# Hand-over from the attention phase to the output-projection phase on the scalar engine, where attention scratch shares memory with the transposed activations

A Trainium2 kernel in raw Bass, reviewed for correctness before it was run.

## The reference

~~~python
import jax, jax.numpy as jnp
from jax import lax
import numpy as np
D_MODEL = 1024
BATCH = 1
SEQ = 512
DEPTH = 1
DEC_BATCH = 1
DEC_SEQ = 512
PAST_LEN = 128
D_MIX = D_MODEL
ATT_HEADS = 8
Q_LORA = 256
KV_LORA = 128
NOPE_DIM = 64
ROPE_DIM = 32
V_DIM = 64
QK_DIM = NOPE_DIM + ROPE_DIM
ATT_WIDTH = ATT_HEADS * V_DIM
HG_HEADS = 4
HG_KEY = 128
HG_VAL = 128
HG_KW = HG_HEADS * HG_KEY
HG_WIDTH = HG_HEADS * HG_VAL
D_FF = 4 * D_MODEL
PLE_DIM = 256
Q_BLOCK = 128
CHUNK = 64
ROPE_THETA = 10000.0
EPS = 1e-6
IN_SIZES = (Q_LORA, KV_LORA, ROPE_DIM, HG_KW, HG_KW, HG_KW, HG_WIDTH, HG_WIDTH)
IN_COLS = sum(IN_SIZES)
IN_SPLITS = tuple(int(s) for s in np.cumsum(IN_SIZES)[:-1])
kernel_name = 'hymba_mla_hgrn2_bidir_encoder'
def rmsnorm(x, gain):
    xf = x.astype(jnp.float32)
    xf = xf * lax.rsqrt(jnp.mean(xf * xf, axis=-1, keepdims=True) + EPS)
    return (xf * gain.astype(jnp.float32)).astype(x.dtype)
def rope_tables(seq_len):
    inv = 1.0 / (ROPE_THETA ** (jnp.arange(0, ROPE_DIM, 2, dtype=jnp.float32) / ROPE_DIM))
    ang = jnp.arange(seq_len, dtype=jnp.float32)[:, None] * inv[None, :]
    return jnp.cos(ang), jnp.sin(ang)
def apply_rope(x, cos, sin):
    c = cos[None, :, None, :].astype(x.dtype)
    s = sin[None, :, None, :].astype(x.dtype)
    x1, x2 = x[..., :ROPE_DIM // 2], x[..., ROPE_DIM // 2:]
    return jnp.concatenate([x1 * c - x2 * s, x2 * c + x1 * s], axis=-1)
def mla(cq, ckv, kr, q_norm, w_uq, kv_norm, w_ukv, cos, sin):
    B, S, _ = cq.shape
    q = (rmsnorm(cq, q_norm) @ w_uq).reshape(B, S, ATT_HEADS, QK_DIM)
    q = jnp.concatenate([q[..., :NOPE_DIM], apply_rope(q[..., NOPE_DIM:], cos, sin)], axis=-1)
    q = q * jnp.asarray(QK_DIM ** -0.5, q.dtype)
    kv = (rmsnorm(ckv, kv_norm) @ w_ukv).reshape(B, S, ATT_HEADS, NOPE_DIM + V_DIM)
    k_nope, v = kv[..., :NOPE_DIM], kv[..., NOPE_DIM:]
    k_rope = apply_rope(kr[:, :, None, :], cos, sin)
    k = jnp.concatenate([k_nope, jnp.broadcast_to(k_rope, (B, S, ATT_HEADS, ROPE_DIM))], axis=-1)
    nb = S // Q_BLOCK
    qb = q.reshape(B, nb, Q_BLOCK, ATT_HEADS, QK_DIM).transpose(1, 0, 2, 3, 4)
    def block(qblk):
        s = jnp.einsum('bqhd,bkhd->bhqk', qblk, k, preferred_element_type=jnp.float32)
        p = jax.nn.softmax(s, axis=-1).astype(v.dtype)
        return jnp.einsum('bhqk,bkhd->bqhd', p, v)
    o = lax.map(block, qb)
    return o.transpose(1, 0, 2, 3, 4).reshape(B, S, ATT_WIDTH)
def hgrn_direction(q, f_pre, v, lb):
    B, S, H, K = q.shape
    V = v.shape[-1]
    nc = S // CHUNK
    lbh = lb.astype(jnp.float32).reshape(H, K)
    f = lbh + (1.0 - lbh) * jax.nn.sigmoid(f_pre.astype(jnp.float32))
    logf = jnp.log(f)
    kk = 1.0 - f
    def to_chunks(t):
        return t.astype(jnp.float32).reshape(B, nc, CHUNK, H, t.shape[-1]).transpose(1, 0, 3, 2, 4)
    xs = (to_chunks(q), to_chunks(kk), to_chunks(v), to_chunks(logf))
    mask = jnp.tril(jnp.ones((CHUNK, CHUNK), dtype=bool))[:, :, None]
    def step(state, inp):
        qc, kc, vc, gc = inp
        b = jnp.cumsum(gc, axis=2)
        diff = jnp.where(mask, b[:, :, :, None, :] - b[:, :, None, :, :], -jnp.inf)
        scores = jnp.sum(qc[:, :, :, None, :] * kc[:, :, None, :, :] * jnp.exp(diff), axis=-1)
        o = (jnp.einsum('bhts,bhsv->bhtv', scores, vc)
             + jnp.einsum('bhtk,bhkv->bhtv', qc * jnp.exp(b), state))
        b_last = b[:, :, -1:, :]
        state = (jnp.exp(b_last[:, :, 0, :])[..., None] * state
                 + jnp.einsum('bhsk,bhsv->bhkv', kc * jnp.exp(b_last - b), vc))
        return state, o
    s0 = jnp.zeros((B, H, K, V), jnp.float32)
    _, o = lax.scan(step, s0, xs)
    return o.transpose(1, 0, 3, 2, 4).reshape(B, S, H, V)
def hgrn2(hq, hf_fwd, hf_bwd, hi, hg, lb_fwd, lb_bwd, out_norm):
    B, S, _ = hq.shape
    q = jax.nn.silu(hq).reshape(B, S, HG_HEADS, HG_KEY)
    v = hi.reshape(B, S, HG_HEADS, HG_VAL)
    ff = hf_fwd.reshape(B, S, HG_HEADS, HG_KEY)
    fb = hf_bwd.reshape(B, S, HG_HEADS, HG_KEY)
    rev = lambda t: jnp.flip(t, axis=1)
    o = hgrn_direction(q, ff, v, lb_fwd) + rev(hgrn_direction(rev(q), rev(fb), rev(v), lb_bwd))
    o = rmsnorm(o, out_norm.reshape(HG_HEADS, HG_VAL)).astype(hq.dtype)
    return o.reshape(B, S, HG_WIDTH) * jax.nn.silu(hg)
def trunk(x, p, lbs, norm_mix_pre, w_in, q_norm, w_uq, kv_norm, w_ukv, att_out_norm, hg_out_norm,
          w_o, norm_mix_post, norm_mlp_pre, w_up, w_down, norm_mlp_post, w_ple, w_ple_gate, norm_ple):
    S = x.shape[1]
    cos, sin = rope_tables(S)
    for i in range(DEPTH):
        h = rmsnorm(x, norm_mix_pre[i])
        z = h @ w_in[i]
        cq, ckv, kr, hq, hff, hfb, hi, hg = jnp.split(z, IN_SPLITS, axis=-1)
        a = rmsnorm(mla(cq, ckv, kr, q_norm[i], w_uq[i], kv_norm[i], w_ukv[i], cos, sin), att_out_norm[i])
        r = hgrn2(hq, hff, hfb, hi, hg, lbs[0, i], lbs[1, i], hg_out_norm[i])
        mix = jnp.concatenate([a, r], axis=-1) @ w_o[i]
        x = x + rmsnorm(mix, norm_mix_post[i])
        h = rmsnorm(x, norm_mlp_pre[i])
        m = jnp.square(jax.nn.relu(h @ w_up[i])) @ w_down[i]
        x = x + rmsnorm(m, norm_mlp_post[i])
        e = p[i] @ w_ple[i]
        gate = jax.nn.sigmoid(x @ w_ple_gate[i])
        x = x + rmsnorm(e * gate, norm_ple[i])
    return x
def setup_inputs(seed: int = 0) -> dict:
    key = jax.random.key(seed)
    ks = jax.random.split(key, 22)
    f32 = jnp.float32
    def nrm(k, shape, scale):
        return jax.random.normal(k, shape, f32) * scale
    def gain(k, shape):
        return 1.0 + 0.01 * jax.random.normal(k, shape, f32)
    return {
        'x_prompt': nrm(ks[0], (BATCH, SEQ, D_MODEL), 1.0),
        'x_sample': nrm(ks[1], (DEC_BATCH, DEC_SEQ, D_MODEL), 1.0),
        'p_prompt': nrm(ks[2], (DEPTH, BATCH, SEQ, PLE_DIM), 1.0),
        'p_sample': nrm(ks[3], (DEPTH, DEC_BATCH, DEC_SEQ, PLE_DIM), 1.0),
        'norm_mix_pre': gain(ks[4], (DEPTH, D_MODEL)),
        'w_in': nrm(ks[5], (DEPTH, D_MODEL, IN_COLS), D_MODEL ** -0.5),
        'q_norm': gain(ks[6], (DEPTH, Q_LORA)),
        'w_uq': nrm(ks[7], (DEPTH, Q_LORA, ATT_HEADS * QK_DIM), Q_LORA ** -0.5),
        'kv_norm': gain(ks[8], (DEPTH, KV_LORA)),
        'w_ukv': nrm(ks[9], (DEPTH, KV_LORA, ATT_HEADS * (NOPE_DIM + V_DIM)), KV_LORA ** -0.5),
        'att_out_norm': gain(ks[10], (DEPTH, ATT_WIDTH)),
        'hg_lb': nrm(ks[11], (2, DEPTH, HG_KW), 0.5),
        'hg_out_norm': gain(ks[12], (DEPTH, HG_WIDTH)),
        'w_o': nrm(ks[13], (DEPTH, D_MIX, D_MODEL), D_MIX ** -0.5),
        'norm_mix_post': gain(ks[14], (DEPTH, D_MODEL)),
        'norm_mlp_pre': gain(ks[15], (DEPTH, D_MODEL)),
        'w_up': nrm(ks[16], (DEPTH, D_MODEL, D_FF), D_MODEL ** -0.5),
        'w_down': nrm(ks[17], (DEPTH, D_FF, D_MODEL), D_FF ** -0.5),
        'norm_mlp_post': gain(ks[18], (DEPTH, D_MODEL)),
        'w_ple': nrm(ks[19], (DEPTH, PLE_DIM, D_MODEL), PLE_DIM ** -0.5),
        'w_ple_gate': nrm(ks[20], (DEPTH, D_MODEL, D_MODEL), D_MODEL ** -0.5),
        'norm_ple': gain(ks[21], (DEPTH, D_MODEL)),
    }
def reference(x_prompt, x_sample, p_prompt, p_sample, norm_mix_pre, w_in, q_norm, w_uq, kv_norm, w_ukv,
              att_out_norm, hg_lb, hg_out_norm, w_o, norm_mix_post, norm_mlp_pre, w_up, w_down,
              norm_mlp_post, w_ple, w_ple_gate, norm_ple):
    lbs = jnp.cumsum(jax.nn.softmax(hg_lb.astype(jnp.float32), axis=1), axis=1)
    lbs = lbs - lbs[:, :1]
    y_prompt = trunk(x_prompt, p_prompt, lbs, norm_mix_pre, w_in, q_norm, w_uq, kv_norm, w_ukv,
                     att_out_norm, hg_out_norm, w_o, norm_mix_post, norm_mlp_pre, w_up, w_down,
                     norm_mlp_post, w_ple, w_ple_gate, norm_ple)
    y_sample = trunk(x_sample, p_sample, lbs, norm_mix_pre, w_in, q_norm, w_uq, kv_norm, w_ukv,
                     att_out_norm, hg_out_norm, w_o, norm_mix_post, norm_mlp_pre, w_up, w_down,
                     norm_mlp_post, w_ple, w_ple_gate, norm_ple)
    return (y_prompt, y_sample)
_drawn_inputs = setup_inputs
def setup_inputs(seed=0):
    import zlib
    import numpy as np
    out = dict(_drawn_inputs(seed))
    spreads = {}
    factors = {'norm_mix_pre': 5.705,
     'q_norm': 22.994,
     'kv_norm': 18.524,
     'att_out_norm': 200.0,
     'hg_out_norm': 40.702,
     'norm_mix_post': 38.855,
     'norm_mlp_pre': 139.894,
     'norm_mlp_post': 189.742,
     'norm_ple': 200.0}
    for name, (base, spread) in spreads.items():
        noise = np.random.default_rng([zlib.crc32(name.encode()), seed]).standard_normal(out[name].shape)
        drawn = base * np.exp(spread * noise) if base else spread * noise
        out[name] = __import__('jax').numpy.asarray(drawn.astype(out[name].dtype))
    for name, factor in factors.items():
        out[name] = (out[name] * factor).astype(out[name].dtype)
    return out
~~~

## The kernel before

This version failed with a data race:

~~~text
RaceCondition: Single-core race (core 0)
WRITE(a_high_95) without proper synchronization with prior op WRITE(square_att_125) which is Activation instruction #358, but this WRITE is only synchronized with Activation instructions through #357.
Prior Instruction I-1734 : ACT Activation wait:S[y_squared6]>=7 out=[dt.float32@square_att_125_set:[[512, 128], [1, 512]], dt.float32@y_stat0_102_set+7:[[8, 128], [1, 1]]] in=[dt.float32@hg_vg_set+3584:[[8192, 128], [1, 512]], 0, 1, 0] func=ActivationFunctionType.Square  update:S[y_squared6]++1
Current Instruction I-1743 : ACT Activation wait:S[y_done]>=11 out=[dt.float32r@a_high_95_set+6144:[[8192, 128], [512, 4], [1, 128]]] in=[dt.float32@ps_set+2560:[[4096, 128], [1, 512]], 0, 1, 0] func=ActivationFunctionType.Copy  update:S[y_a_high]++1
~~~

Parts that the change does not touch are left out, as marked.

~~~python
from contextlib import ExitStack
import numpy as np
import concourse.bass as bass
from concourse import mybir
F32 = mybir.dt.float32
F32R = mybir.dt.float32r
I32 = mybir.dt.int32
U8 = mybir.dt.uint8
ALU = mybir.AluOpType
ACT = mybir.ActivationFunctionType
AX = mybir.AxisListType
P = 128
BANK = 512
BANKS = 8
SEQ = 512
T = 1024
TT = T // P
D = 1024
KD = D // P
FF = 4 * D
Q_LORA, KV_LORA, ROPE, NOPE, VD = 256, 128, 32, 64, 64
QK = NOPE + ROPE
AH = 8
HH = 4
HK = 128
LATENT = Q_LORA + KV_LORA + ROPE
PLE = 256
EPS = 1e-6
CHUNKS = SEQ // P
LEVELS = 7
RAW = 4
SPLIT = 2
TRIP = 4
# ... lines 34 to 37 left out
def trunk_kernel(nc, x, p, norm_mix_pre, w_in, w_uq, w_ukv, att_out_norm, hg_lb, hg_out_norm,
                 w_o, norm_mix_post, norm_mlp_pre, w_up, w_down, norm_mlp_post, w_ple, w_ple_gate, norm_ple,
                 rope_cos, rope_sin, latent_gain, y):
    with ExitStack() as top:
        def sem(ctx, name):
            return ctx.enter_context(nc.semaphore(name))
        def sb(ctx, name, shape, dt=F32, side="left"):
            return ctx.enter_context(nc.sbuf_tensor(name, shape, dt, side=side))
        def row(v):
            return v[0:1, :].to_broadcast([P, v.shape[1]]) if v.shape[0] == 1 else v
        ps = top.enter_context(nc.psum_tensor("ps", [P, BANKS, BANK], F32))
# ... lines 49 to 78 left out
        JOBS_DVE, JOBS_ACT = 4 + 16 + 4, 16 + 4
        def front_of():
# ... lines 81 to 96 left out
            XTILES, XPAIRS, XAHEAD = len(tiles_x), 3, 2
            SIGMOIDS = [unit for unit in units if unit[0] in ("q", "f", "b", "hg")]
# ... lines 99 to 897 left out
        def back_of():
# ... lines 899 to 909 left out
            TILES = len(tiles_of)
            RING, AHEAD = 4, 2
# ... lines 912 to 917 left out
                if kind == "up8":
                    return [4 * (q % 2) + q // 2 for q in range(8)]
                if kind == "dn8":
                    return list(range(8))
                if kind == "dn4":
                    return [4 * (h == 0 and n == 1) + i for i in range(4)]
                return [4 * (kind == "gate") + i for i in range(4)]
            D3, G00, G01 = seg_at["dn4", 7, 1, 1], seg_at["gate", 0, 0, 0], seg_at["gate", 0, 0, 1]
            before = {(0, 1): [(0, 4)], (0, 2): [(0, 5)], (0, 3): [(0, 6)], (0, 4): [(0, 7)],
                      (2, 4): [(1, 0)], (2, 6): [(1, 1)], (3, 1): [(1, 2)], (3, 3): [(1, 3)],
                      (4, 4): [(1, 4)], (4, 5): [(1, 5)], (4, 7): [(1, 6)], (5, 0): [(1, 7)],
                      (D3, 1): [(2, 0)], (D3, 2): [(2, 1)], (D3, 3): [(2, 2)], (G00, 0): [(2, 3)],
                      (G00, 4): [(2, 4)], (G00, 6): [(2, 5)], (G01, 0): [(2, 6)], (G01, 2): [(2, 7)],
                      (G01, 5): [(3, n) for n in range(4)]}
            turn_bank = [[6, 6, 6, 6, 4, 6, 4, 6], [4, 6, 0, 2, 4, 6, 4, 6], [4, 6, 4, 6, 0, 2, 0, 2]]
            steps = [("turn", 0, t) for t in range(4)]
            for s, seg in enumerate(segs):
                for k in range(depth[seg[0]]):
                    steps += [("turn", stage, t) for stage, t in before.get((s, k), [])] + [("mm", s, k)]
            done_at, count = {}, 0
            for kind, a, b in steps:
                if kind == "turn":
                    for part in range(2 if a < 3 else 1):
                        count += 1
                        done_at["turn", a, b, part] = count
                else:
                    for i in range(len(banks_of(a)) if b == depth[segs[a][0]] - 1 else 1):
                        count += 1
                        done_at["bank", a, b, i] = count
                    done_at["tile", first[a] + b] = count
            def weight_of(n):
                s, k = tiles_of[n]
                kind, f, h, half = segs[s]
                cols = slice(half * BANK, (half + 1) * BANK)
                if kind == "wo":
                    return w_o[k * P:(k + 1) * P, cols]
                if kind in ("up4", "up8"):
                    return w_up[k * P:(k + 1) * P, f * BANK:(f + 1) * BANK]
                if kind in ("dn8", "dn4"):
                    return w_down[f * BANK + k * P:f * BANK + (k + 1) * P, cols]
                if kind == "gate":
                    return w_ple_gate[k * P:(k + 1) * P, cols]
                return w_ple[k * P:(k + 1) * P, cols]
            KB, KP, RELUS, SQUARES = 4, 2, 4, 2
            QT, HW = SEQ // P, AH * VD
            STEPS = TT * AH
            total = at("total", [P, TT, D], F32, total_at_byte)
            a_high = at("a_high", [P, 2, KD, BANK], F32R, a_at)
            a_low = at("a_low", [P, 2, KD, BANK], F32R, a_at + 32768)
            x_res = at("x_res", [P, TT, D], F32, x_at)
            hid_high = at("hid_high", [P, KB, T], F32R, hid_at)
            hid_low = at("hid_low", [P, KB, T], F32R, hid_at + 16384)
            wy_low = at("wy_low", [P, PAIRS, BANK], F32R, wy_low_at)
            wy_high = at("wy_high", [P, PAIRS, BANK], F32R, pair_at_byte)
            stat = [at(f"y_stat{i}", [P, TT], F32, stat_at + 32 * i) for i in range(20)]
            (ssq6, mean6, rstd6, ssq7a, ssq7b, sum7, rstd7, ssq7x, mean7x, rstd7x, ssq8, mean8, rstd8, ssq9a, ssq9b, sum9,
             rstd9) = stat[:17]
            prob = at("prob", [P, 2, SEQ], F32, a_at + 16384)
            prob_t = at("prob_t", [P, 2, QT, P], F32, a_at + 20480)
            square_hg = at("square_hg", [P, SEQ], F32, a_at + 24576)
            square_att = at("square_att", [P, SEQ], F32, a_at + 26624)
            top_neg = at("top_neg", [P, 2], F32, stat_at + 640)
            prob_sum = at("prob_sum", [P, 2, AH], F32, stat_at + 672)
            prob_inv = at("prob_inv", [P, 2, AH], F32, stat_at + 736)
            hg_ssq, hg_mean, hg_rstd = (at(n, [P, TT * HH], F32, stat_at + 800 + 128 * i)
                                        for i, n in enumerate(("hg_ssq", "hg_mean", "hg_rstd")))
            att_out = hg_vg[:, 0, :, :]
            att_gain = gain[:, HH * HK:]
            h_tile = [at(f"h_tile{i}", [P, D], F32, recur_at_byte + 4096 * i) for i in range(2)]
            gain_post = at("gain_post", [P, D], F32, recur_at_byte + 8192)
            gain_pre = at("gain_pre", [P, D], F32, recur_at_byte + 12288)
            gain_mlp = at("gain_mlp", [P, D], F32, recur_at_byte)
            gain_ple = at("gain_ple", [P, D], F32, recur_at_byte + 4096)
            relu = at("relu", [P, RELUS, BANK], F32, recur_at_byte + 8192)
            square = at("square_hid", [P, SQUARES, BANK], F32, gain_at_byte)
            junk = at("junk_y", [P, D], F32, gain_at_byte)
            p_tile = at("p_tile", [P, TT, PLE], F32, recur_at_byte + 8192)
            p_high = at("p_high", [P, KP, T], F32R, hid_at)
            p_low = at("p_low", [P, KP, T], F32R, hid_at + 8192)
            gate = at("gate", [P, 2, 4, BANK], F32, hid_at + 16384)
            root = float(D) ** 0.5
            (s_full, top_made, p_made, pt_full, pt_dve, pt_act, pv_done, inverted, o_read, hg_squared, hg_summed, hg_mean_made,
             hg_rstd_made, hg_scaled, hg_gated, hg_done) = (
                 sem(top, "p5_" + n) for n in (
                     "s_full", "top_made", "p_made", "pt_full", "pt_dve", "pt_act", "pv_done", "inverted", "o_read",
                     "hg_squared", "hg_summed", "hg_mean", "hg_rstd", "hg_scaled", "hg_gated", "hg_done"))
            loaded = [sem(top, f"y_w_loaded{i}") for i in range(RING)]
            (high_made, low_made, done, x_loaded, post_in, pre_in, mlp_in, ple_in, p_in, squared6, mean6_made,
             rstd6_made, scaled6, a_high_made, a_split, squared7, evicted, sum7_made, rstd7_made, added7, squared7x,
             mean7x_made, rstd7x_made, tile7_made, relu_act, relu_dve, hid_high_made, hid_squared, hid_made, summed) = (
                 sem(top, "y_" + n) for n in (
                     "w_high", "w_low", "done", "x_in", "post_in", "pre_in", "mlp_in", "ple_in", "p_in",
                     "squared6", "mean6", "rstd6", "scaled6", "a_high", "a_split", "squared7", "evicted", "sum7",
                     "rstd7", "added7", "squared7x", "mean7x", "rstd7x", "tile7", "relu_act", "relu_dve", "hid_high", "hid_squared",
                     "hid", "summed"))
            (squared8, mean8_made, rstd8_made, scaled8, added8, p_high_made, p_split, gate_made, product, squared9,
             sum9_made, rstd9_made, scaled9, added9, stored) = (
                 sem(top, "y_" + n) for n in ("squared8", "mean8", "rstd8", "scaled8", "added8", "p_high", "p_split",
                                            "gate", "product", "squared9", "sum9", "rstd9", "scaled9", "added9",
                                            "stored"))
            def high(act, n):
                if n >= TILES:
                    return
                act.wait_ge(loaded[n % RING], 16 * (n // RING + 1))
                if n >= PAIRS:
                    act.wait_ge(done, done_at["tile", n - PAIRS])
                act.activation(wy_high[:, n % PAIRS, :], w_raw[:, n % RING, :], ACT.Copy).then_inc(high_made, 1)
            def turned(act, stage, t):
                for part in range(2):
                    act.wait_ge(done, done_at["turn", stage, t, part])
                    act.activation(a_high[:, t // 4, 4 * part:4 * part + 4, t % 4 * P:(t % 4 + 1) * P],
                                   ps[:, turn_bank[stage][t] + part, :].rearrange("p (k t) -> p k t", k=4),
                                   ACT.Copy).then_inc(a_high_made, 1)
            def low(pool, n):
                if n >= TILES:
                    return
                pool.wait_ge(high_made, n + 1)
                pool.tensor_tensor(wy_low[:, n % PAIRS, :], w_raw[:, n % RING, :],
                                   wy_high[:, n % PAIRS, :].bitcast(F32), ALU.subtract).then_inc(low_made, 1)
            def low_of(dve, stage, t):
                for part in range(2):
                    dve.wait_ge(a_high_made, (8 * stage + t) * 2 + part + 1)
                    here = (slice(None), t // 4, slice(4 * part, 4 * part + 4), slice(t % 4 * P, (t % 4 + 1) * P))
                    dve.tensor_tensor(a_low[here],
                                      ps[:, turn_bank[stage][t] + part, :].rearrange("p (k t) -> p k t", k=4),
                                      a_high[here].bitcast(F32), ALU.subtract).then_inc(a_split, 1)
            def turn(pe, stage, t):
                bank = turn_bank[stage][t] if stage < 3 else t
                if stage == 0:
                    pe.wait_ge(scaled6, t + 1)
                    pe.wait_ge(hg_done, t + 1)
                    if t == 4:
                        pe.wait_ge(o_read, TT)
                    if t in (1, 2, 3, 5):
                        pe.wait_ge(a_split, 2 * (4 if t == 5 else t))
                    elif t in (6, 7):
                        pe.wait_ge(a_split, 2 * (t - 2) + 2)
                elif stage == 1:
                    pe.wait_ge(tile7_made, t + 1)
                    if t < 2:
                        pe.wait_ge(evicted, 4 + 2 * t + 2)
                    elif t < 6:
                        pe.wait_ge(evicted, 8 + 2 * (t - 2) + 2)
                    else:
                        pe.wait_ge(a_split, 16 + 2 * (t - 2) + 2)
                elif stage == 2:
                    pe.wait_ge(added8, t + 1)
                    if t in (0, 1):
                        pe.wait_ge(summed, 112 + 4 + 2 * t + 2)
                    elif t in (4, 5):
                        pe.wait_ge(summed, 112 + 12 + 2 * (t - 4) + 2)
                    else:
                        pe.wait_ge(a_split, 32 + 2 * (t - 2) + 2)
                else:
                    pe.wait_ge(p_in, 16)
                    pe.wait_ge(a_split, 48)
                    for i in range(4):
                        last = pe.transpose(ps[:, bank, i * P:(i + 1) * P],
                                            p_tile[:, 4 * (t % 2) + i, t // 2 * P:(t // 2 + 1) * P], ident[:, :])
                    last.then_inc(done, 1)
                    return
                for part in range(2):
                    for i in range(4):
                        c0 = (4 * part + i) * P
                        if stage == 0:
                            src = recur[:, t, i, :] if part else att_out[:, t, c0:c0 + P]
                        else:
                            src = h_tile[t % 2][:, c0:c0 + P] if stage == 1 else x_res[:, t, c0:c0 + P]
                        last = pe.transpose(ps[:, bank + part, i * P:(i + 1) * P], src, ident[:, :])
                    last.then_inc(done, 1)
            def act_attention(act):
                for s in range(STEPS + 3):
                    t, h = s // AH, s % AH
                    if s < STEPS:
                        act.wait_ge(top_made, s + 1)
                        if s >= 2:
                            act.wait_ge(pt_full, s - 1)
                        if h == 0 and t >= 2:
                            act.wait_ge(o_read, t - 1)
                        act.activation(prob[:, s % 2, :], ps[:, s % 2, :], ACT.Exp, bias=top_neg[:, s % 2:s % 2 + 1],
                                       accum_out=prob_sum[:, t % 2, h:h + 1]).then_inc(p_made, 1)
                    r = s - 1
                    if r % 2 and 0 < r < STEPS:
                        act.wait_ge(pt_full, r + 1)
                        if r >= 2:
                            act.wait_ge(pv_done, r - 1)
                        act.activation(prob_t[:, 1, :, :].rearrange("p k q -> p (k q)"), ps[:, 3, :],
                                       ACT.Copy).then_inc(pt_act, 1)
                    if h == 2 and t < TT:
                        if t:
                            act.wait_ge(hg_summed, t)
                        act.activation(square_hg[:, :], recur[:, t, :, :].rearrange("p h v -> p (h v)"),
                                       ACT.Square).then_inc(hg_squared, 1)
                    if h == 3 and 1 <= t < TT:
                        norm_square(act, t - 1)
                    if h == 4 and 2 <= t < 6:
                        turned(act, 0, t - 2)
                    if s in (STEPS - 4, STEPS - 2):
                        high(act, (s - STEPS + 4) // 2)
                norm_square(act, TT - 1)
            def norm_square(act, t):
                act.wait_ge(o_read, t + 1)
                if t:
                    act.wait_ge(squared6, t)
                act.activation(square_att[:, :], att_out[:, t, :], ACT.Square, accum_out=ssq6[:, t:t + 1]).then_inc(squared6, 1)
            def pool_attention(pool):
                def norm_root(t):
                    pool.wait_ge(mean6_made, t + 1)
                    pool.tensor_tensor(rstd6[:, t:t + 1], mean6[:, t:t + 1], minus_half[:, 0:1], ALU.pow).then_inc(rstd6_made, 1)
                for t in range(TT):
                    cols = slice(t * HH, (t + 1) * HH)
                    pool.wait_ge(hg_mean_made, t + 1)
                    pool.tensor_tensor(hg_rstd[:, cols], hg_mean[:, cols], minus_half[:, 0:HH], ALU.pow).then_inc(hg_rstd_made, 1)
                    if t:
                        norm_root(t - 1)
                low(pool, 0)
                low(pool, 1)
                norm_root(TT - 1)
            def dve_attention(dve):
                def read_outputs(t):
                    dve.wait_ge(pv_done, (t + 1) * AH)
                    dve.reciprocal(prob_inv[:, t % 2, :], prob_sum[:, t % 2, :]).then_inc(inverted, 1)
                    dve.wait_ge(inverted, t + 1)
                    dve.tensor_tensor(att_out[:, t, :].rearrange("p (h v) -> p h v", v=VD),
                                      ps[:, 4 + t % 2, :].rearrange("p (h v) -> p h v", v=VD),
                                      prob_inv[:, t % 2, :].unsqueeze(2).broadcast_to([P, AH, VD]),
                                      ALU.mult).then_inc(o_read, 1)
                def norm_mean(t):
                    dve.wait_ge(squared6, t + 1)
                    dve.tensor_scalar(mean6[:, t:t + 1], ssq6[:, t:t + 1], 1.0 / HW, EPS, ALU.mult, ALU.add).then_inc(mean6_made, 1)
                def norm_scale(t):
                    dve.wait_ge(rstd6_made, t + 1)
                    dve.scalar_tensor_tensor(out=att_out[:, t, :], in0=att_out[:, t, :], scalar=rstd6[:, t:t + 1],
                                             in1=att_gain, op0=ALU.mult, op1=ALU.mult).then_inc(scaled6, 1)
                def hgrn_norm(t, part):
                    tile = recur[:, t, :, :]
                    cols = slice(t * HH, (t + 1) * HH)
                    if part == 0:
                        dve.wait_ge(hg_squared, t + 1)
                        dve.tensor_reduce(hg_ssq[:, cols], square_hg[:, :].rearrange("p (h v) -> p h v", h=HH), AX.X,
                                          ALU.add).then_inc(hg_summed, 1)
                        dve.wait_ge(hg_summed, t + 1)
                        dve.tensor_scalar(hg_mean[:, cols], hg_ssq[:, cols], 1.0 / HK, EPS, ALU.mult,
                                          ALU.add).then_inc(hg_mean_made, 1)
                    if part == 1:
                        dve.wait_ge(hg_rstd_made, t + 1)
                        dve.tensor_tensor(tile, tile, hg_rstd[:, cols].unsqueeze(2).broadcast_to([P, HH, HK]),
                                          ALU.mult).then_inc(hg_scaled, 1)
                    if part == 2:
                        dve.wait_ge(hg_scaled, t + 1)
                        dve.tensor_tensor(tile, tile, hg_vg[:, 1, t, :].rearrange("p (h v) -> p h v", h=HH),
                                          ALU.mult).then_inc(hg_gated, 1)
                    if part == 3:
                        dve.wait_ge(hg_gated, t + 1)
                        dve.tensor_tensor(tile, tile, gain[:, 0:HH * HK].rearrange("p (h v) -> p h v", h=HH),
                                          ALU.mult).then_inc(hg_done, 1)
                dve.wait_ge(gains_in, 32)
                for s in range(STEPS + 2):
                    t, h = s // AH, s % AH
                    if s < STEPS:
                        dve.wait_ge(s_full, s + 1)
                        if s >= 2:
                            dve.wait_ge(p_made, s - 1)
                        dve.tensor_reduce(top_neg[:, s % 2:s % 2 + 1], ps[:, s % 2, :], AX.X, ALU.max,
                                          negate=True).then_inc(top_made, 1)
                    r = s - 1
                    if r % 2 == 0 and 0 <= r < STEPS:
                        dve.wait_ge(pt_full, r + 1)
                        if r >= 2:
                            dve.wait_ge(pv_done, r - 1)
                        dve.tensor_copy(prob_t[:, 0, :, :].rearrange("p k q -> p (k q)"), ps[:, 2, :]).then_inc(pt_dve, 1)
                    if t < TT:
                        if h in (3, 5, 6, 7):
                            hgrn_norm(t, (3, 5, 6, 7).index(h))
                        if t and h == 2:
                            read_outputs(t - 1)
                        if t and h == 4:
                            norm_mean(t - 1)
                        if t and h == 7:
                            norm_scale(t - 1)
                        if 2 <= t < 6 and h == 5:
                            low_of(dve, 0, t - 2)
                read_outputs(TT - 1)
                norm_mean(TT - 1)
                norm_scale(TT - 1)
            def pe_attention(pe):
                pe.wait_ge(job_dve, JOBS_DVE)
                pe.wait_ge(job_act, JOBS_ACT)
                pe.wait_ge(placed, 16 * 9)
                for s in range(STEPS + 2):
                    t, h = s // AH, s % AH
                    if s < STEPS:
                        if s >= 2:
                            pe.wait_ge(p_made, s - 1)
                        pe.matmul(ps[:, s % 2, :], q_t[:, h, t * P:(t + 1) * P],
                                  k_t4[:, h, t // QT * SEQ:(t // QT + 1) * SEQ], start=True, stop=True).then_inc(s_full, 1)
                    if 1 <= s <= STEPS:
                        r = s - 1
                        pe.wait_ge(p_made, r + 1)
                        if r >= 2:
                            pe.wait_ge(pt_act if r % 2 else pt_dve, r // 2)
                        for k in range(QT):
                            last = pe.transpose(ps[:, 2 + r % 2, k * P:(k + 1) * P], prob[:, r % 2, k * P:(k + 1) * P],
                                                ident[:, :])
                        last.then_inc(pt_full, 1)
                    if s >= 2:
                        r = s - 2
                        tr, hr = r // AH, r % AH
                        if hr == 0 and tr >= 2:
                            pe.wait_ge(o_read, tr - 1)
                        pe.wait_ge(pt_act if r % 2 else pt_dve, r // 2 + 1)
                        for k in range(QT):
                            last = pe.matmul(ps[:, 4 + tr % 2, hr * VD:(hr + 1) * VD], prob_t[:, r % 2, k, :],
                                             v_att[:, tr // QT * QT + k, hr * VD:(hr + 1) * VD], start=k == 0, stop=k == QT - 1)
                        last.then_inc(pv_done, 1)
                    if h == 3 and 2 <= t < 6:
                        turn(pe, 0, t - 2)
            def sp_tail(sp):
                def load(n):
                    if n >= RING:
                        sp.wait_ge(low_made, n - RING + 1)
                    sp.dma_start(w_raw[:, n % RING, :], weight_of(n)).then_inc(loaded[n % RING], 16)
                for n in range(TILES):
                    load(n)
                    if n == 4:
                        sp.wait_ge(s_full, STEPS)
                    if 4 <= n < 4 + TT:
                        t = n - 4
                        sp.dma_start(x_res[:, t, :], x[t * P:(t + 1) * P, :]).then_inc(x_loaded, 16)
                    if n == first[0] + 7:
                        sp.wait_ge(done, done_at["turn", 0, 7, 1])
                        sp.dma_start(gain_post[:, :], row(norm_mix_post)).then_inc(post_in, 16)
                        sp.dma_start(gain_pre[:, :], row(norm_mlp_pre)).then_inc(pre_in, 16)
                    if n == first[seg_at["dn8", 0, 0, 0]]:
                        sp.wait_ge(done, done_at["turn", 1, 7, 1])
                        sp.dma_start(gain_mlp[:, :], row(norm_mlp_post)).then_inc(mlp_in, 16)
                        sp.dma_start(gain_ple[:, :], row(norm_ple)).then_inc(ple_in, 16)
                    if n == first[D3]:
                        sp.wait_ge(hid_made, 64)
                        sp.dma_start(p_tile[:, :, :], p.rearrange("(i p) d -> p i d", p=P)).then_inc(p_in, 16)
                for t in range(TT):
                    sp.wait_ge(added9, t + 1)
                    sp.dma_start(y[t * P:(t + 1) * P, :], x_res[:, t, :]).then_inc(stored, 16)
                sp.wait_ge(stored, 16 * TT)
            def act_tail(act):
                def mixed(h, n):
                    s = seg_at["wo", 0, h, n]
                    if h:
                        act.wait_ge(squared7x, 4)
                    for i in range(4):
                        if squared_so_far[0]:
                            act.wait_ge(squared7, squared_so_far[0])
                        act.wait_ge(done, done_at["bank", s, 7, i])
                        act.activation(junk[:, 0:BANK], ps[:, banks_of(s)[i], :], ACT.Square,
                                       accum_out=(ssq7a, ssq7b)[n][:, 4 * h + i:4 * h + i + 1]).then_inc(squared7, 1)
                        squared_so_far[0] += 1
                squared_so_far = [0]
                def squares7x(t):
                    act.wait_ge(squared7, squared_so_far[0])
                    if t:
                        act.wait_ge(squared7x, t)
                    act.wait_ge(added7, t + 1)
                    act.activation(junk[:, :], x_res[:, t, :], ACT.Square,
                                   accum_out=ssq7x[:, t:t + 1]).then_inc(squared7x, 1)
                def relu_of(s, q, n):
                    act.wait_ge(done, done_at["bank", s, 7, q])
                    if n >= RELUS:
                        act.wait_ge(hid_squared, n - RELUS + 1)
                        act.wait_ge(hid_high_made, n - RELUS + 1)
                    act.activation(relu[:, n % RELUS, :], ps[:, banks_of(s)[q], :], ACT.Relu).then_inc(relu_act, 1)
                def hid_high_of(s, q, n):
                    kind, f, h, _ = segs[s]
                    m, half = (q, h) if kind == "up4" else (q // 2, q % 2)
                    act.wait_ge(relu_dve if n % 2 else relu_act, n // 2 + 1)
                    act.activation(hid_high[:, m, half * BANK:(half + 1) * BANK], relu[:, n % RELUS, :],
                                   ACT.Square).then_inc(hid_high_made, 1)
                def hidden(s, q, n):
                    relu_of(s, q, n)
                    if q:
                        hid_high_of(s, q - 1, n - 1)
                    hid_high_of(s, q, n)
                def squares8(t):
                    if t:
                        act.wait_ge(squared8, t)
                    act.wait_ge(summed, 112 + 8 * (t // 4) + 4 + t % 4 + 1)
                    act.activation(junk[:, :], total[:, t, :], ACT.Square,
                                   accum_out=ssq8[:, t:t + 1]).then_inc(squared8, 1)
                def gates(h, n):
                    s = seg_at["gate", 0, h, n]
                    for i in range(4):
                        act.wait_ge(done, done_at["bank", s, 7, i])
                        if h:
                            act.wait_ge(product, 4 * n + i + 1)
                        act.activation(gate[:, n, i, :], ps[:, banks_of(s)[i], :], ACT.Sigmoid).then_inc(gate_made, 1)
                def squares9(h, n):
                    for i in range(4):
                        c9 = 8 * h + 4 * n + i
                        if c9:
                            act.wait_ge(squared9, c9)
                        act.wait_ge(product, c9 + 1)
                        act.activation(junk[:, 0:BANK], total[:, 4 * h + i, n * BANK:(n + 1) * BANK], ACT.Square,
# ... lines 1319 to 1726 left out
INPUTS = ['x', 'p', 'norm_mix_pre', 'w_in', 'w_uq', 'w_ukv', 'att_out_norm', 'hg_lb',
          'hg_out_norm', 'w_o', 'norm_mix_post', 'norm_mlp_pre', 'w_up', 'w_down', 'norm_mlp_post', 'w_ple',
          'w_ple_gate', 'norm_ple', 'rope_cos', 'rope_sin', 'latent_gain']
def rope_tables():
# ... lines 1731 to 1733 left out
    return (np.ascontiguousarray(np.tile(np.concatenate([cos, cos]), (P // ROPE, 1))),
            np.ascontiguousarray(np.tile(np.concatenate([-sin, sin]), (P // ROPE, 1))))
# ... lines 1736 to 1748 left out
def kernel(**inputs):
# ... lines 1750 to 1753 left out
    args = [nc.dram_tensor(f"in_{n}", arrays[f"in_{n}"].shape, mybir.dt.from_np(arrays[f"in_{n}"].dtype),
                           kind="ExternalInput").ap() for n in INPUTS]
    y = nc.dram_tensor("y", (T, D), F32, kind="ExternalOutput").ap()
# ... lines 1757 to 1760 left out
~~~

## The change

Attention scratch (`prob`, `prob_t`, `square_hg`, `square_att`) lives in the second half of `a_high`, which the back phase fills with transposed token tiles 4 to 7 once attention has ended. The change makes the scalar engine wait at the end of `act_attention` until its own last square of the attention output has completed. It also waits until the vector engine has finished the last reduction over `square_hg`. After that the scratch is free, and `turned(act, 0, t)` may write over it.

~~~diff
--- before.py
+++ after.py
@@ -1114,8 +1114,10 @@
                         turned(act, 0, t - 2)
                     if s in (STEPS - 4, STEPS - 2):
                         high(act, (s - STEPS + 4) // 2)
                 norm_square(act, TT - 1)
+                act.wait_ge(squared6, TT)
+                act.wait_ge(hg_summed, TT)
             def norm_square(act, t):
                 act.wait_ge(o_read, t + 1)
                 if t:
                     act.wait_ge(squared6, t)
~~~

## The check

The check is the build for the chip, then a run in the instruction-level simulator with its race detector on. The run must end, and the outputs must be finite and agree with the reference within bounds. The ways it can end:

A. it passes
B. a data race: two accesses to the same memory (SBUF, PSUM or DRAM) that nothing orders, a PSUM bank conflict among them
C. a semaphore race: a wait that different increments can meet, or an increment or clear that is not ordered with a wait and can change what the wait sees
D. deadlock or hang: instructions wait on each other for ever, whether the build finds the cycle, the simulator stops, or the run times out
E. NaN or inf turns up in an output or on the way
F. wrong values: finite, but they differ from the reference by more than the check allows
G. a read of memory that was never written or still holds another tile's data, or an access out of bounds
H. the build refuses the kernel: no space, an operand or instruction that the hardware rules do not allow, or a check of the builder such as low-precision accumulation
I. the chip stops the program with an error

## The review, before the run

**Overlay.**
- `a_high` is [P, 2, 8, 512] of four bytes, so its second half covers bytes 16384 to 32767 from `a_at`.
- In that half sit `prob` (16384–20479), `prob_t` (20480–24575), `square_hg` (24576–26623) and `square_att` (26624–28671).
- The reported write starts at element 6144, which is byte 24576: tile 4, part 1. Its k=4 run lands in `square_hg` and its k=5 run in `square_att`.

**`square_att`.**
- The only writer is ACT, in `norm_square`. The result is discarded; only `accum_out` is used.
- The last write is `norm_square(act, TT - 1)`, instruction #358. It waits for `squared6` at 7, so its own completion (8) was awaited by nothing before the tile 4 write.
- PE's `done` could not carry it. For tile 4, PE waits for `scaled6` at 5 and `o_read` at 8, and neither depends on the eighth square. The newest ACT instruction PE had seen was the last `pt_act` copy, which fits the reported #357.
- `act.wait_ge(squared6, TT)` closes this exactly. The increment is attached to the ACTIVATE, and the Trainium skill's PSUM page says that engine-attached updates fire on instruction completion.

**Counts.**
- `squared6` rises at h == 3 for t = 1..7 (tiles 0..6) and once after the loop: 8 = TT. ACT is its only incrementer.
- `hg_summed` rises once per `hgrn_norm(t, 0)` for t = 0..7: 8 = TT. DVE is its only incrementer.
- Neither wait can be met by a foreign increment.

**`square_hg`.** ACT writes it at h == 2 behind `hg_summed` at t, and DVE reduces it at h == 3. The last read now precedes every tail write through `act.wait_ge(hg_summed, TT)`. Safe.

**`prob` and `prob_t` under part 0.**
- Their readers are PE transposes and PV matmuls, all issued before the tail turns. ACT waits for `done_at["turn", 0, t, part]`.
- The writers reach PE through `p_made` at 64 and `pt_act`/`pt_dve` at 32 each. Safe.
- The report stopped at part 1 of tile 4, so part 0 had already gone through. Tiles 5 to 7 write other columns of the same blocks under the same order.

**Deadlock.** `norm_square(7)` already waits for `o_read` at 8. DVE issues `read_outputs(7)` after `hgrn_norm(7, 0)`, so `hg_summed` at 8 is certain by then. The `squared6` wait needs only an instruction already issued. Pool's `norm_root(7)` and DVE's `norm_scale(7)` need nothing from later ACT code. No cycle.

**PSUM banks in the transition.**
- Turns 0 to 3 use banks 6 and 7 behind `a_split` at 2t.
- Turn 4 uses banks 4 and 5 behind `o_read` at 8, turn 5 waits for `a_split` 8, turn 6 for 10 and turn 7 for 12. Each matches the previous user of its banks.
- Within a tile, DVE's `low_of` waits for the matching `a_high_made`, so ACT and DVE do not read one bank together.
- Banks 0 to 3 are free for later matmuls: PE has seen `p_made` 64 and both `pt` counts at 32.

**Other reuse.**
- `junk` over `gain`: the first write follows seg 0's last matmul, which follows turn 7 and so `scaled6` 8 and `hg_done` 8.
- `x_res` loads wait for `s_full` at STEPS. That suits an overlay on the QK operands, although the definition of `x_at` is not shown.
- `a_low`'s second half is written after `a_high_made`, hence after all attention PE reads.

**Numerics and shapes.** These are untouched. The softmax sum, the division at `read_outputs` and the [att, hgrn] concatenation order in `turn` read correctly.

**Least trusted place.** The omitted tail bodies deserve the least trust. Seg 1 appears to take banks 4 to 7, as the `evicted` thresholds in stage 1 suggest, and would need `a_split` up to 16 before it writes them; that wait is not shown. The `relu` overlay on `gain_post` and `gain_pre` also depends on ACT's unseen order. Nothing past instruction 1743 is proven by the earlier report, so a second race there is the main residual risk.

A 0.70, B 0.18, C 0.02, D 0.03, E 0.01, F 0.03, G 0.01, H 0.01, I 0.01.

Forecast: A

## The result

The version passed the check.

## Why

**The reported pair.** The earlier run decides the cause. The failing write goes to `a_high_95_set+6144` as four runs of 128. `a_high` has rows of 2 × 8 × 512 elements, so 6144 = 4096 + 4·512. That is the second half, k = 4 to 7, token column 0, which makes it tile 4, part 1.

The wait `S[y_done]>=11` agrees. Turns 0 to 3 give 8 counts, the first matmul step of segment 0 gives the ninth, and turn 4 gives the tenth and eleventh. The k = 5 run starts at byte 26624 past `a_at`, exactly where `square_att` starts.

The prior instruction reads `hg_vg_set+3584`, which is 7·512. It is therefore `norm_square(act, TT - 1)`.

**Why the old order was not enough.** Both writes are on the scalar engine, but nothing that the second depended on waited for the first to complete. `norm_square` for tile 7 waits for `o_read` at 8 and for `squared6` only at 7. Turn 4 on PE waits for `scaled6` at 5, `hg_done` at 5 and `o_read` at 8, and none of these depends on the eighth square. By code order, the last scalar instruction PE had seen is the final `pt_act` copy just before it, which fits "only synchronized with Activation instructions through #357".

**Why it holds now.** `act.wait_ge(squared6, TT)` asks for 8. The loop raises `squared6` seven times (h == 3, t = 1 to 7), and the call after the loop raises it once more. The wait stands after that call and before the tail, so the square has completed before any second-half write of `a_high`.

**Slips that would break it (not run).**
- Waiting for `TT - 1` would add nothing, because `norm_square` already waits for 7. The same race should return.
- With the new `squared6` wait placed before the last `norm_square`, the scalar engine would wait for 8 while the only remaining increment stood behind that wait in its own queue. That is a deadlock.

**`square_hg`.** The k = 4 run falls in this buffer, but the code already ordered it. DVE executes `dve.wait_ge(hg_summed, t + 1)` for t = 7 before it reaches `read_outputs(TT - 1)`. That call raises `o_read` to 8, and the last `norm_square` waits for `o_read` at 8. By this chain `act.wait_ge(hg_summed, TT)` is already implied. It states the hand-over in plain sight and costs no ordering risk, since `hg_summed` reaches 8 with no help from later scalar code.

**`prob` and `prob_t`.** Part 0 of tiles 4 to 7 overwrites these. PE has seen `p_made` at 64 and both `pt_act` and `pt_dve` at 32. It has also issued every attention read before turn 4, and the scalar engine waits for that turn's `done`.

**PSUM reuse in the turns.** Turn 4 takes banks 4 and 5 behind `o_read` at 8. Turns 5, 6 and 7 wait for `a_split` at 8, 10 and 12, which are the splits of turns 3, 4 and 5, the previous users of their banks. `low_of` in turn waits for `a_high_made`, so a split also proves the scalar engine's read finished.

**Not settled.** No run has only one of the two waits, so that the first alone suffices is an argument from code. The later phases in omitted lines passed with the rest, but the text shown does not explain their order.

## On a chip

The pass leaves open real overlap and accuracy on the chip: the Trainium skill's "ScalarE: Activation LUTs" page says back-to-back ACTIVATEs overlap by about 93 ns and that measured `exp` is off by up to 165 ULP. The added wait covers the overlap for this pair, as the code shows. Nothing shown says how closely the simulator models either effect, and no chip run is shown.

## The review in hindsight

The review was right. The deciding step was decoding the reported write to tile 4, part 1, with its k = 5 run in `square_att`. It then found that neither `scaled6` at 5 nor `o_read` at 8 carries the eighth square. Counting `squared6` to 8 = TT showed that the new wait closes exactly that gap.

One misattribution lies in the paragraph on `square_hg`: "The last read now precedes every tail write through `act.wait_ge(hg_summed, TT)`." This credits the new line with an order that already existed. DVE's own wait on `hg_summed` at 8 precedes `read_outputs(7)`, and the last `norm_square` waits for the resulting `o_read` at 8. The review's deadlock paragraph says by the same chain that `hg_summed` at 8 "is certain by then", but its `square_hg` paragraph did not use that. The forecast does not suffer from it.

The chance it gave to a second race lay in bodies that are left out above. The pass closed that doubt, not the review's reading.

## What to carry to other kernels

When scratch of one phase shares memory with a buffer of the next, list the last writer of each scratch region as well as its last reader, even when its data are thrown away. Program order on one engine did not count as an order between two writes here; a wait for the completion of the last write did. Count the semaphore to its final value, since a wait one short does not prove that the last instruction has completed. Place such a wait after the instruction that raises it when both are on the same queue.
